# A change to a kernel

A Trainium2 kernel in Tile for eight cores. Each change is traced through the code before it is run; then its result is given, and at the end why.

## The inputs

From the reference program:

~~~python
D_MODEL = 1024
BATCH = 1
SEQ = 512
DEPTH = 2
CTX_LEN = 256
GRID_W = 64
HEAD_DIM = 64
GLA_HEADS = 4
GLA_DK = 32
GLA_DV = 64
GLA_RANK = 16
GLA_TAU = 16.0
GLA_CHUNK = 64
NAT_HEADS = 4
NAT_WIN_ROWS = 8
NAT_WIN_COLS = 16
SWA_Q_HEADS = 8
SWA_KV_HEADS = 2
SWA_WINDOW = 128
SWA_BLOCK = SWA_WINDOW
ROPE_BASE = 10000.0
N_EXPERTS = 16
EXPERT_FF = 1024
CAPACITY_FACTOR = 2
NORM_EPS = 1e-6
GLA_WIDTH = GLA_HEADS * GLA_DV
NAT_WIDTH = NAT_HEADS * HEAD_DIM
SWA_WIDTH = SWA_Q_HEADS * HEAD_DIM
MIX_WIDTH = GLA_WIDTH + NAT_WIDTH + SWA_WIDTH
KV_WIDTHS = (GLA_HEADS * GLA_DK, GLA_WIDTH, GLA_RANK, GLA_RANK, NAT_WIDTH, NAT_WIDTH, SWA_KV_HEADS * HEAD_DIM, SWA_KV_HEADS * HEAD_DIM)
Q_WIDTHS = (GLA_HEADS * GLA_DK, GLA_WIDTH, NAT_WIDTH, SWA_WIDTH)
KV_WIDTH = sum(KV_WIDTHS)
IN_WIDTH = KV_WIDTH + sum(Q_WIDTHS)
kernel_name = 'hybrid_dit_gla_natten_swa_ecmoe'
_drawn_inputs = setup_float32
def setup_float32(seed: int = 0) -> dict:
    key = jax.random.key(0)
    ks = jax.random.split(key, 18)
    def nrm(k, shape, scale):
        return jax.random.normal(k, shape, jnp.float32) * scale
    return {
        'x': nrm(ks[0], (BATCH, SEQ, D_MODEL), 1.0),
        'c': nrm(ks[1], (BATCH, D_MODEL), 1.0),
        'ctx': nrm(ks[2], (BATCH, CTX_LEN, D_MODEL), 1.0),
        'c_ctx': nrm(ks[3], (D_MODEL,), 1.0),
        'w_mod': nrm(ks[4], (DEPTH, D_MODEL, 6 * D_MODEL), 0.5 * D_MODEL ** -0.5),
        'b_mod': nrm(ks[5], (DEPTH, 6 * D_MODEL), 0.02),
        'norm_gains': 1.0 + nrm(ks[6], (DEPTH, 4, D_MODEL), 0.05),
        'w_in': nrm(ks[7], (DEPTH, D_MODEL, IN_WIDTH), D_MODEL ** -0.5),
        'w_out': nrm(ks[8], (DEPTH, MIX_WIDTH, D_MODEL), MIX_WIDTH ** -0.5),
        'gla_a_up': nrm(ks[9], (DEPTH, 2, GLA_RANK, GLA_HEADS * GLA_DK), GLA_RANK ** -0.5),
        'gla_a_bias': 1.0 + nrm(ks[10], (DEPTH, 2, GLA_HEADS * GLA_DK), 0.5),
        'gla_norm': 1.0 + nrm(ks[11], (DEPTH, GLA_DV), 0.05),
        'nat_rpb': nrm(ks[12], (DEPTH, NAT_HEADS, 2 * NAT_WIN_ROWS - 1, 2 * NAT_WIN_COLS - 1), 0.02),
        'swa_sink': nrm(ks[13], (DEPTH, SWA_Q_HEADS), 0.5),
        'w_router': nrm(ks[14], (DEPTH, D_MODEL, N_EXPERTS), D_MODEL ** -0.5),
        'w_gate': nrm(ks[15], (DEPTH, N_EXPERTS, D_MODEL, EXPERT_FF), D_MODEL ** -0.5),
        'w_up': nrm(ks[16], (DEPTH, N_EXPERTS, D_MODEL, EXPERT_FF), D_MODEL ** -0.5),
        'w_down': nrm(ks[17], (DEPTH, N_EXPERTS, EXPERT_FF, D_MODEL), EXPERT_FF ** -0.5),
    }
def setup_float32(seed=0):
    import zlib
    import numpy as np
    out = dict(_drawn_inputs(seed))
    spreads = {}
    factors = {'nat_rpb': 8.0, 'swa_sink': 8.0}
    for name, (base, spread) in spreads.items():
        noise = np.random.default_rng([zlib.crc32(name.encode()), seed]).standard_normal(out[name].shape)
        drawn = base * np.exp(spread * noise) if base else spread * noise
        out[name] = __import__('jax').numpy.asarray(drawn.astype(out[name].dtype))
    for name, factor in factors.items():
        out[name] = (out[name] * factor).astype(out[name].dtype)
    return out
def setup_inputs():
    return {k: jnp.asarray(v).astype(jnp.bfloat16) for k, v in setup_float32(0).items()}
~~~

## The kernel

This version passes the check below. Parts that the changes do not touch are left out, as marked.

~~~python
import numpy as np
import concourse.bass as bass
from concourse import mybir
F32 = mybir.dt.float32
F16 = mybir.dt.float16
BF = mybir.dt.bfloat16
ACT = mybir.ActivationFunctionType
ALU = mybir.AluOpType
AX = mybir.AxisListType
NEG = -30000.0
ALL = ("core_a", "core_b", "hbm")
GROUPS = [list(range(8))]
def input_shard_spec():
    return {
        "x": (None, ALL, None),
        "ctx": (None, ALL, None),
        "w_mod": (None, None, ALL),
        "b_mod": (None, ALL),
        "w_gate": (None, ALL, None, None),
        "w_up": (None, ALL, None, None),
        "w_down": (None, ALL, None, None),
    }
def _tables():
# ... lines 24 to 79 left out
    same = blk[:, None] == blk[None, :]
# ... lines 81 to 127 left out
    t["iota"] = np.tile(np.arange(64, dtype=np.float32), (128, 1))
# ... lines 129 to 142 left out
    def pack(parts, dt):
        n = sum(p.shape[-1] for p in parts)
        out = np.zeros((8, 128, n), dt)
        o = 0
        for p in parts:
            p = np.broadcast_to(p, (8,) + p.shape) if p.ndim == 2 else p
            out[:, :p.shape[1], o:o + p.shape[2]] = p
            o += p.shape[2]
        return out.reshape(1024, n)
# ... lines 152 to 167 left out
    return t
def kernel(tc, ins, outs):
    nc = tc.nc
    from contextlib import ExitStack
    with ExitStack() as st:
        _body(tc, nc, ins, outs, st)
def _body(tc, nc, ins, outs, st):
    V, S, PE, G = nc.vector, nc.scalar, nc.tensor, nc.gpsimd
    wp = st.enter_context(tc.sbuf_pool(name="wp", bufs=1))
    sp = st.enter_context(tc.sbuf_pool(name="sp", bufs=1))
# ... lines 178 to 182 left out
    pid = S.partition_id()
    spid = nc.sync.partition_id()
    T = _tables()
    offs = T["offs"]
    misc = px.tile([128, 512], F32, name="misc")
    turn = [0]
    def small():
        turn[0] = (turn[0] + 1) % 4
        return misc[:, 64 * turn[0]:64 * turn[0] + 64]
    def warm(n, on=None):
        for _ in range(n):
            gate(PE.matmul(misc[:, 256:512], lhsT=id16, rhs=swam[:, 0:256], start=True, stop=True), on)
    def mm(shape, dt=F32, nm="mm"):
        return pm.tile(shape, dt, name=nm, tag="mm")
    def big(shape, dt=F32, nm="big"):
        return pb.tile(shape, dt, name=nm, tag="big")
    def gate(d, on):
        if on is not None:
            tc.add_manual_dep(d.ins, on.ins.name, mybir.DependencyInfo(mybir.DependencyClass.Sync, mybir.DependencyReason.DATA), reason="pace")
    gb = sp.tile([48, 2, 128], BF, name="gb")
    bb = sp.tile([7, 2, 128], BF, name="bb")
    rb = sp.tile([120, 4, 32], BF, name="rb")
# ... lines 205 to 207 left out
    cs = sp.tile([128, 2, 8], BF, name="cs")
    nc.sync.dma_start(out=cs[:, 0, :], in_=ins["c"][0, :].rearrange("(p k) -> p k", p=128))
    nc.scalar.dma_start(out=cs[:, 1, :], in_=ins["c_ctx"][:].rearrange("(p k) -> p k", p=128))
    wms = []
    def load_mod(l, on=None):
        wm = wp.tile([128, 8, 768], BF, name=f"wm{l}", tag="wd0")
        src = ins["w_mod"][l, :, :].rearrange("(p k) n -> p k n", p=128)
        for hh in range(0, 8, 2):
            gate(nc.sync.dma_start(out=wm[:, hh:hh + 2, :], in_=src[:, hh:hh + 2, :]), on)
        wms.append(wm)
    dF16 = nc.inline_tensor(T["F16"], name="c_F16")
    dF32 = nc.inline_tensor(T["F32"], name="c_F32")
    dBF = nc.inline_tensor(T["BF"], name="c_BF")
    dMS = nc.inline_tensor(T["modsel"], name="c_MS")
    dOH = nc.inline_tensor(T["nat1h"], name="c_OH")
    x = sp.tile([96, 1024], F32, name="x")
    xb = sp.tile([96, 1024], BF, name="xb", tag="hx")
    tF16 = sp.tile([128, T["F16"].shape[1]], F16, name="tF16")
    tF32 = sp.tile([128, T["F32"].shape[1]], F32, name="tF32")
    tBF = sp.tile([128, T["BF"].shape[1]], BF, name="tBF")
    ts = sp.tile([24, 576], F16, name="ts")
    oh = sp.tile([128, 16, 64], F16, name="oh", tag="B8")
    nE = 24 + 128 + 64
    ng = ins["norm_gains"]
    load_mod(0)
    nc.scalar.dma_start(out=gb[8:24, :, :], in_=ng[:, 0:2, :].rearrange("l g (i c) -> (g i) l c", c=128))
    nc.scalar.dma_start(out=gb[32:48, :, :], in_=ng[:, 2:4, :].rearrange("l g (i c) -> (g i) l c", c=128))
    nc.scalar.dma_start(out=tF16[:, 0:nE], in_=dF16[bass.ds(pid * 128, 128), 0:nE])
    nc.scalar.dma_start(out=xb[0:64, :], in_=ins["x"][0, :, :])
    nc.scalar.dma_start(out=xb[64:96, :], in_=ins["ctx"][0, :, :])
    nc.gpsimd.dma_start(out=bb[0:6, :, :], in_=ins["b_mod"][:, :].rearrange("l (t c) -> t l c", c=128))
    nc.gpsimd.dma_start(out=rb[:, 0, 0:31], in_=ins["nat_rpb"][:, :, :, :].rearrange("l h r d -> (l h r) d"))
    nc.gpsimd.dma_start(out=ts[:], in_=dMS[:, :])
    nc.sync.dma_start(out=oh[:].rearrange("d a c -> d (a c)"), in_=dOH[:, :])
    G.tensor_copy(out=rb[:, 1:4, 0:31], in_=rb[:, 0:1, 0:31].broadcast_to([120, 3, 31]))
    def tab(name, rows=128):
        o, w = offs[name]
        if name == "modsel":
            return ts[:]
        src = tF32 if name in ("ident32", "cumf", "cumb", "rev", "slotm", "reset", "esel", "iota", "erow") else tF16
        return src[0:rows, o:o + w]
    id16, id32 = tab("ident16"), tab("ident32")
    rope, swam = tab("rope", 64), tab("swam")
    cumf, cumb, rev = tab("cumf", 96), tab("cumb", 96), tab("rev", 96)
    glam, slotm, reset = tab("glam", 96), tab("slotm"), tab("reset")
    esel, erow, iota, rsum = tab("esel", 16), tab("erow"), tab("iota"), tab("rsum")
    modsel = tab("modsel", 24).rearrange("p (t q) -> p t q", t=6)
    gsel, bsel, natsel = tab("gsel", 48), tab("bsel", 7), tab("natsel", 120)
    tiel, tiec = tBF[:, 0:560], tBF[:, 560:832]
    ones32 = sp.tile([128, 96], F32, name="ones32")
    G.memset(ones32[:], 1.0)
    eps = sp.tile([128, 1], F32, name="eps")
    V.memset(eps[:], 1e-6)
    V.tensor_copy(out=x[:], in_=xb[:])
    se = sp.tile([128, 16], F32, name="se")
    sT = sp.tile([128, 2, 8], F16, name="sT")
    csf = cs[:].rearrange("p j k -> p (j k)")
    S.activation(out=se[:], in_=csf, func=ACT.Exp, scale=-1.0)
    V.tensor_scalar(out=se[:], in0=se[:], scalar1=1.0, scalar2=None, op0=ALU.add)
    V.reciprocal(out=se[:], in_=se[:])
    V.tensor_tensor(out=sT[:].rearrange("p j k -> p (j k)"), in0=se[:], in1=csf, op=ALU.mult)
    MR = [sp.tile([24, 8, 128], F16, name=f"MR{l}") for l in range(2)]
    def make_mod(l):
        if l == 0:
            gp_, ps = mm([128, 12])[:], mm([128, 6, 2])[:]
        else:
            gp_, ps = misc[:, 256:268], misc[:, 272:284].rearrange("p (t j) -> p t j", j=2)
        PE.matmul(gp_, lhsT=gb[:, l, :], rhs=gsel, start=True, stop=True)
        mg = sp.tile([128, 12], F32, name="mg", tag="mg")
        V.tensor_copy(out=mg[:], in_=gp_)
        PE.matmul(ps.rearrange("p t j -> p (t j)"), lhsT=bb[:, l, :], rhs=bsel, start=True, stop=False)
        for k in range(8):
            for t in range(6):
                PE.matmul(ps[:, t, :], lhsT=wms[l][:, k, 128 * t:128 * t + 128], rhs=sT[:, :, k], start=False, stop=(k == 7 and t == 5))
        return ps, mg
    def share_mod(l, ps, mg):
        m32 = sp.tile([128, 12], F32, name="m32", tag="m32")
        mh = sp.tile([128, 24], F16, name="mh", tag="mh")
        V.tensor_tensor(out=m32[:], in0=ps.rearrange("p t j -> p (t j)"), in1=mg[:], op=ALU.mult)
        V.tensor_copy(out=mh[:, 0:12], in_=m32[:])
        V.tensor_tensor(out=mh[:, 12:24], in0=m32[:], in1=mh[:, 0:12], op=ALU.subtract)
        tp = mm([24, 128], F16)
        PE.transpose(tp[:], mh[:], id16)
        mrow = sp.tile([24, 128], F16, name=f"mrow{l}")
        mop = V.tensor_copy(out=mrow[:], in_=tp[:])
        with tc.collective(replica_groups=GROUPS, shared_outs=[MR[l][:]], sems=1) as cc:
            i1 = cc.remote_dma_broadcast_einops(MR[l][:], mrow[:], remote_sem=cc.sems[0], repeat="R p n -> S p R n")
            cc.wait_inc(cc.sems[0], i1, acquire=[MR[l][:]])
        return mop
    def one(shape=(128, 512)):
        return pb.tile(list(shape), F32, name="one", tag="big")
    W = {}
    def load_in(l, on=None, part=None):
        if part in (None, 0):
            W["in", l] = wp.tile([128, 8, 2336], BF, name=f"win{l}", tag="win")
        wi = W["in", l]
        src = ins["w_in"][l, :, :].rearrange("(k p) n -> p k n", p=128)
        for i, (c0, c1) in enumerate(((416, 800), (800, 1184), (0, 416), (1824, 2336), (1184, 1568), (1568, 1824))):
            if part is None or part == (0, 1, 2, 2, 3, 3)[i]:
                gate(nc.sync.dma_start(out=wi[:, :, c0:c1], in_=src[:, :, c0:c1]), on)
    def load_w(l, key, on=None, n=2):
        tg, nm, e = {"out": ("wd1", "w_out", None), "g0": ("wg0", "w_gate", 0), "u0": ("wu0", "w_up", 0), "d0": ("wd0", "w_down", 0),
                     "g1": ("win", "w_gate", 1), "u1": (None, "w_up", 1), "d1": ("wd1", "w_down", 1)}[key]
        if key == "g1":
            gu = wp.tile([128, 2, 8, 1024], BF, name=f"gu{l}", tag="win")
            W["g1", l] = gu[:, 0]
            W["u1", l] = gu[:, 1]
        elif key != "u1":
            W[key, l] = wp.tile([128, 8, 1024], BF, name=f"{key}_{l}", tag=tg)[:]
        w = W[key, l]
        src = (ins[nm][l, :, :] if e is None else ins[nm][l, e, :, :]).rearrange("(k p) n -> p k n", p=128)
        for k in range(0, 8, n):
            gate(nc.sync.dma_start(out=w[:, k:k + n, :], in_=src[:, k:k + n, :]), on)
    load_in(0, part=0)
    mrow_op = share_mod(0, *make_mod(0))
    load_in(0, mrow_op, part=1)
    nc.sync.dma_start(out=tF16[:, nE:], in_=dF16[bass.ds(spid * 128, 128), nE:])
    bias = sp.tile([128, 2, 2, 512], F16, name="bias")
    tp = mm([128, 64])
    PE.matmul(tp[:], lhsT=rb[:].rearrange("p g d -> p (g d)"), rhs=natsel, start=True, stop=True)
    rH = sp.tile([128, 2, 4, 8], F16, name="rH")
    V.tensor_copy(out=rH[:].rearrange("d h x r -> d x h r"), in_=tp[:].rearrange("d (x h r) -> d x h r", h=2, r=8))
    pss = [big([128, 2, 16, 32]) for _ in range(2)]
    for a in range(16):
        for hp in range(2):
            for b in range(4):
                PE.matmul(pss[b // 2][64 * hp:64 * hp + 64, b % 2, a, :], lhsT=oh[32 * b:32 * b + 32, a, :], rhs=rH[32 * b:32 * b + 32, hp, :, :], start=True, stop=True, tile_position=(32 * b, 64 * hp))
    bv = bias[:].rearrange("p l i (b r a) -> p b (l i) r a", b=4, r=8)
    for b in range(4):
        i_ = pss[b // 2][:, b % 2].rearrange("p a (x r) -> p x r a", r=8)
        if b % 2 == 0:
            V.tensor_copy(out=bv[:, b], in_=i_)
        else:
            S.activation(out=bv[:, b], in_=i_, func=ACT.Copy)
    qbd = sp.tile([128, 2, 2, 64], F16, name="qbd")
    G.memset(qbd[:], 0.0)
    qcbd = sp.tile([128, 2, 2, 32], F16, name="qcbd")
    G.memset(qcbd[:], 0.0)
    qsL = sp.tile([128, 2, 4, 64], F16, name="qsL")
    G.memset(qsL[:], 0.0)
    qcs = sp.tile([128, 2, 4, 32], F16, name="qcs")
    G.memset(qcs[:], 0.0)
    qb = sp.tile([128, 2, 4, 96], F32, name="qb")
    G.memset(qb[:], 0.0)
    qi = sp.tile([128, 2, 4, 96], F16, name="qi")
    G.memset(qi[:], 0.0)
    Pg = sp.tile([96, 2, 4, 96], F16, name="Pg")
    G.memset(Pg[:], 0.0)
    Wup = sp.tile([33, 2, 256], BF, name="Wup")
    G.memset(Wup[:], 0.0)
    gaT = sp.tile([33, 96], F16, name="gaT")
    G.memset(gaT[:], 1.0)
    ones = sp.tile([1, 128], F16, name="ones")
    G.memset(ones[:], 1.0)
    sinkc = sp.tile([128, 2, 4], F16, name="sinkc")
    sinkx = sp.tile([128, 2, 2], F16, name="sinkx")
    sinkr = sp.tile([1, 16], BF, name="sinkr")
    gng = sp.tile([96, 2, 64], BF, name="gng")
    wr = sp.tile([128, 2, 8, 16], BF, name="wr")
    def sink_setup():
        sps = mm([128, 2, 8])
        PE.matmul(sps[:].rearrange("p l h -> p (l h)"), lhsT=ones[:], rhs=sinkr[:], start=True, stop=True)
        for hp in range(2):
            V.tensor_copy(out=sinkc[64 * hp:64 * hp + 64], in_=sps[64 * hp:64 * hp + 64].rearrange("p l (i h) -> p l i h", h=2)[:, :, :, hp])
        for hp in range(4):
            V.tensor_copy(out=sinkx[32 * hp:32 * hp + 32], in_=sps[32 * hp:32 * hp + 32].rearrange("p l (g h) -> p l g h", h=4)[:, :, :, hp])
    def rstd_of(src, n, ncols, rows, tagp):
        r = rp.tile([rows, ncols], F32, name="rstd", tag="rstd" + tagp)
        S.activation(out=r[:], in_=src, func=ACT.Ln, scale=1.0 / n, bias=eps[0:rows, :])
        S.activation(out=r[:], in_=r[:], func=ACT.Exp, scale=-0.5)
        return r
    def sumsq(src, rows):
        junk = sp.tile([96, 1024], F16, name="junk", tag="junk")
        ss = rp.tile([96, 1], F32, name="ss", tag="ss")
        S.activation(out=junk[0:rows, :], in_=src, func=ACT.Square, accum_out=ss[0:rows, :])
        return ss
    def mod_rows(l, j, alloc=(mm, mm)):
        out = []
        for hf in range(2):
            ps = alloc[hf]([96, 512])
            for i in range(4 * hf, 4 * hf + 4):
                R_, t = divmod(8 * j + i, 6)
                last = PE.matmul(ps[:, 128 * (i - 4 * hf):128 * (i - 4 * hf) + 128], lhsT=modsel[:, t, :], rhs=MR[l][:, R_, :], start=True, stop=True)
            out.append(ps)
        return out, last
    def mods(l, ph):
        A, first = mod_rows(l, 3 * ph + 1)
        SH, _ = mod_rows(l, 3 * ph, (mm, one))
        return A, SH, first
    def mods_post(l, ph):
        GP = sp.tile([96, 1024], F16, name=f"GP{l}{ph}", tag="GP")
        ps, _ = mod_rows(l, 3 * ph + 2)
        for hf in range(2):
            S.activation(out=GP[:, 512 * hf:512 * hf + 512], in_=ps[hf][:], func=ACT.Copy)
        return GP
    HV = (slice(0, 512), slice(512, 1024))
    def rstd_bias(parts, rows, first):
        b = rp.tile([96, 1], F32, name="rb_", tag="rb_")
        V.tensor_scalar(out=b[0:rows], in0=parts[0:rows, first:first + 1], scalar1=1.0 / 1024, scalar2=1e-6, op0=ALU.mult, op1=ALU.add)
        return b
    def rstd2(parts, rows, b, second):
        q = rp.tile([96, 1], F32, name="rs_", tag="rs_")
        S.activation(out=q[0:rows], in_=parts[0:rows, second:second + 1], func=ACT.Ln, scale=1.0 / 1024, bias=b[0:rows])
        S.activation(out=q[0:rows], in_=q[0:rows], func=ACT.Exp, scale=-0.5)
        return q[0:rows]
    def sq_half(src, parts, hf, rows):
        junk = sp.tile([96, 512], F16, name="junk", tag="junk")
        return S.activation(out=junk[0:rows, :], in_=src, func=ACT.Square, accum_out=parts[0:rows, hf:hf + 1])
    def residual(ops, GP, rows, sw=1, out=None):
        parts = rp.tile([96, 2], F32, name="pa", tag="pa")
        t = sp.tile([96, 1024], F32, name="t", tag="t")
        for hf in range(2):
            sq_half(ops[hf ^ sw][0:rows, :], parts, hf ^ sw, rows)
            if hf == 1:
                b = rstd_bias(parts, rows, sw)
            V.tensor_tensor(out=t[0:rows, HV[hf]], in0=ops[hf][0:rows, :], in1=GP[0:rows, HV[hf]], op=ALU.mult)
        q = rstd2(parts, rows, b, 1 - sw)
        p2 = rp.tile([96, 2], F32, name="pa", tag="pa")
        for hf in range(2):
            d = V.scalar_tensor_tensor(out=(x if out is None else out)[0:rows, HV[hf]], in0=t[0:rows, HV[hf]], scalar=q, in1=x[0:rows, HV[hf]], op0=ALU.mult, op1=ALU.add)
        return p2, d
    def prenorm(A, SH, rows, out, parts):
        t = sp.tile([96, 1024], F32, name="t", tag="t")
        for hf in range(2):
            sq_half(x[0:rows, HV[hf]], parts, hf, rows)
            if hf == 1:
                b = rstd_bias(parts, rows, 0)
            V.tensor_tensor(out=t[0:rows, HV[hf]], in0=x[0:rows, HV[hf]], in1=A[hf][0:rows, :], op=ALU.mult)
        q = rstd2(parts, rows, b, 1)
        for hf in range(2):
            V.scalar_tensor_tensor(out=out[0:rows, HV[hf]], in0=t[0:rows, HV[hf]], scalar=q, in1=SH[hf][0:rows, :], op0=ALU.mult, op1=ALU.add)
        return q
    def make_router(l):
        at = mm([128, 2, 8, 2])
        for i, sec in enumerate((4, 3)):
            for k in range(8):
                R_, t = divmod(8 * sec + k, 6)
                PE.matmul(at[:, i, k, :], lhsT=MR[l][:, R_, :], rhs=modsel[:, t, 0:96:64], start=True, stop=True)
        asb = sp.tile([128, 2, 8, 2], F32, name="asb", tag="asb")
        V.tensor_copy(out=asb[:], in_=at[:])
        WA = sp.tile([128, 2, 8, 2, 16], F32, name="WA", tag="WA")
        for i in range(2):
            for j in range(2):
                G.tensor_tensor(out=WA[:, i, :, j, :], in0=wr[:, l, :, :], in1=asb[:, i, :, j].unsqueeze(2).broadcast_to([128, 8, 16]), op=ALU.mult)
        return WA
    def router_cst(WA):
        cp = mm([96, 2, 16])
        for k in range(8):
            PE.matmul(cp[:], lhsT=ones32[:, 0:96], rhs=WA[:, 1, k, :, :], start=(k == 0), stop=(k == 7))
        cst = sp.tile([96, 16], F32, name="cst", tag="cst")
        V.tensor_copy(out=cst[0:64], in_=cp[0:64, 0, :])
        V.tensor_copy(out=cst[64:96], in_=cp[64:96, 1, :])
        return cst
    for l in range(2):
        two = l == 0
        rows = 96 if two else 64
        if l == 0:
            A, SH, first = mods(0, 0)
            gate(nc.sync.dma_start(out=tF32[:], in_=dF32[bass.ds(spid * 128, 128), :]), first)
            load_in(0, first, part=2)
            for d in range(2):
                gate(nc.gpsimd.dma_start(out=Wup[16 * d:16 * d + 16, :, 128 * d:128 * d + 128], in_=ins["gla_a_up"][:, d, :, :].rearrange("l r n -> r l n")), mrow_op)
            gate(nc.gpsimd.dma_start(out=Wup[32:33, :, :], in_=ins["gla_a_bias"][:, :, :].rearrange("l d n -> l (d n)").unsqueeze(0)), mrow_op)
            gate(nc.gpsimd.dma_start(out=sinkr[:], in_=ins["swa_sink"][:, :].rearrange("l h -> (l h)").unsqueeze(0)), mrow_op)
            gate(nc.gpsimd.dma_start(out=gng[:], in_=ins["gla_norm"][:, :].unsqueeze(0).broadcast_to([96, 2, 64])), mrow_op)
            for ll in range(2):
                gate(nc.gpsimd.dma_start(out=wr[:, ll, :, :], in_=ins["w_router"][ll, :, :].rearrange("(k p) e -> p k e", p=128)), mrow_op)
        wi = W["in", l]
        h16 = sp.tile([96, 1024], F16, name="h16", tag="h16")
        if l == 0:
            parts = rp.tile([96, 2], F32, name="pa", tag="pa")
        prenorm(A, SH, 96, h16, parts)
        tp = mm([128, 8, 96], F16)
        hT = sp.tile([128, 8, 96], F16, name="hT", tag="hT")
        for hf in range(2):
            for k in range(4 * hf, 4 * hf + 4):
                PE.transpose(tp[:, k, :], h16[:, 128 * k:128 * k + 128], id16[0:96, 0:96])
            o_, i_ = hT[:, 4 * hf:4 * hf + 4, :].rearrange("p k t -> p (k t)"), tp[:, 4 * hf:4 * hf + 4, :].rearrange("p k t -> p (k t)")
            if hf == 0:
                S.activation(out=o_, in_=i_, func=ACT.Copy)
            else:
                V.tensor_copy(out=o_, in_=i_)
        def proj(c0, n):
            ps = mm([96, 512])
            for k in range(8):
                PE.matmul(ps[:, 0:n], lhsT=hT[:, k, :], rhs=wi[:, k, c0:c0 + n], start=(k == 0), stop=(k == 7))
            return ps
        k16 = sp.tile([96, 384], F16, name="k16", tag="k16")
        v16 = sp.tile([96, 384], F16, name="v16", tag="v16")
        q16 = sp.tile([96, 768], F16, name="q16", tag="h16")
        def do_rope(dst, ps, c0, nh):
            src = ps[0:64, c0:c0 + 64 * nh]
            tt = sp.tile([64, 2, 512], F16, name="tt", tag="t")
            t1, t2 = tt[:, 0, :], tt[:, 1, :]
            n = 64 * nh
            cos = rope[:, 0:64].unsqueeze(1).broadcast_to([64, nh, 64])
            V.tensor_tensor(out=t1[:, 0:n].rearrange("p (h d) -> p h d", h=nh), in0=src.rearrange("p (h d) -> p h d", h=nh), in1=cos, op=ALU.mult)
            s4 = src.rearrange("p (h x d) -> p h x d", x=4, d=16)
            o4 = t2[:, 0:n].rearrange("p (h x d) -> p h x d", x=4, d=16)
            for y in range(2):
                for ax in range(2):
                    sn = rope[:, 64 + 32 * ax + 16 * y:64 + 32 * ax + 16 * y + 16].unsqueeze(1).broadcast_to([64, nh, 16])
                    V.tensor_tensor(out=o4[:, :, 2 * ax + y, :], in0=s4[:, :, 2 * ax + 1 - y, :], in1=sn, op=ALU.mult)
            if nh == 8:
                V.tensor_tensor(out=dst, in0=t1.rearrange("p (w i d) -> p w i d", w=2, d=64), in1=t2.rearrange("p (w i d) -> p w i d", w=2, d=64), op=ALU.add)
            else:
                V.tensor_tensor(out=dst, in0=t1[:, 0:n], in1=t2[:, 0:n], op=ALU.add)
        ps = proj(928, 256)
        do_rope(k16[0:64, 256:384], ps, 0, 2)
        S.activation(out=k16[64:96, 256:384], in_=ps[64:96, 0:128], func=ACT.Copy)
        S.activation(out=v16[:, 256:384], in_=ps[:, 128:256], func=ACT.Copy)
        ps = proj(416, 512)
        V.tensor_copy(out=k16[:, 0:256], in_=ps[:, 0:256])
        S.activation(out=v16[:, 0:256], in_=ps[:, 256:512], func=ACT.Copy)
        ps = proj(0, 416)
        gk = sp.tile([96, 128], F32, name="gk", tag="gk")
        ga = sp.tile([96, 32], F32, name="ga", tag="ga")
        gv16 = sp.tile([96, 256], F16, name="gv16", tag="gv16")
        V.tensor_copy(out=gk[:], in_=ps[:, 0:128])
        V.tensor_copy(out=ga[:], in_=ps[:, 384:416])
        S.activation(out=gv16[:], in_=ps[:, 128:384], func=ACT.Copy)
        kT = sp.tile([128, 3, 96], F16, name="kT", tag="junk")
        tp = mm([128, 3, 96], F16)
        for i in range(3):
            PE.transpose(tp[:, i, :], k16[:, 128 * i:128 * i + 128], id16[0:96, 0:96])
        kop = V.tensor_copy(out=kT[:].rearrange("p h t -> p (h t)"), in_=tp[:].rearrange("p h t -> p (h t)"))
        KT = sp.tile([128, 8, 288], F16, name="KT", tag="B9")
        VV = sp.tile([128, 6, 384], F16, name="VV", tag="C4")
        VL, VC = VV[:, 0:4, :], VV[:, 4:6, :]
        with tc.collective(replica_groups=GROUPS, shared_outs=[KT[:], VV[:]], sems=3) as cc:
            i1 = cc.remote_dma_broadcast_einops(KT[:], kT[:].rearrange("p h t -> p (h t)"), remote_sem=cc.sems[0], repeat="R d f -> S d R f")
            i2 = cc.remote_dma_broadcast_einops(VL, v16[0:64, :], remote_sem=cc.sems[1], repeat="R (b a) f -> S (R a) b f", sizes={"a": 16})
            i3 = cc.remote_dma_broadcast_einops(VC, v16[64:96, :], remote_sem=cc.sems[2], repeat="R (b a) f -> S (R a) b f", sizes={"a": 16})
            if l == 0:
                load_in(0, kop, part=3)
                nc.sync.dma_start(out=tBF[:], in_=dBF[:, :])
            cc.wait_inc(cc.sems[0], i1, acquire=[KT[:]])
            cc.wait_inc(cc.sems[1], i2, acquire=[VL])
            cc.wait_inc(cc.sems[2], i3, acquire=[VC])
        tp = mm([32, 96])
        PE.transpose(tp[:], ga[:], id32[0:96, 0:96])
        V.tensor_copy(out=gaT[0:32, :], in_=tp[:])
        bg = big([128, 1024])
        zp, rps = bg[0:96, 0:256], bg[0:96, 512:768]
        PE.matmul(zp, lhsT=gaT[:], rhs=Wup[:, l, :], start=True, stop=True)
        la = sp.tile([96, 256], F32, name="la", tag="lA")
        lt = sp.tile([96, 256], F32, name="lt", tag="lt")
        S.activation(out=lt[:], in_=zp, func=ACT.Abs)
        S.activation(out=lt[:], in_=lt[:], func=ACT.Exp, scale=-1.0)
        S.activation(out=lt[:], in_=lt[:], func=ACT.Ln, bias=1.0)
        V.scalar_tensor_tensor(out=la[:], in0=zp, scalar=0.0, in1=lt[:], op0=ALU.min, op1=ALU.subtract)
        for d in range(2):
            PE.matmul(rps[:, 128 * d:128 * d + 128], lhsT=rev[:, 96 * d:96 * d + 96], rhs=la[:, 128 * d:128 * d + 128], start=True, stop=True)
        ekd = sp.tile([96, 2, 128], F32, name="ekd", tag="eg")
        S.activation(out=ekd[:].rearrange("p d k -> p (d k)"), in_=rps, func=ACT.Exp)
        kd = sp.tile([96, 2, 128], F16, name="kd", tag="kd")
        V.tensor_tensor(out=kd[:], in0=ekd[:], in1=gk[:].unsqueeze(1).broadcast_to([96, 2, 128]), op=ALU.mult)
        bg = big([128, 1024])
        cps, stp = bg[:, 0:388].rearrange("p (d f) -> p d f", d=2), bg[:, 512:768].rearrange("p (s f) -> p s f", s=4)
        for d, cm in ((0, cumf), (1, cumb)):
            PE.matmul(cps[:, d, :], lhsT=la[:, 128 * d:128 * d + 128], rhs=cm, start=True, stop=True)
        E4 = sp.tile([128, 4, 2, 96], F32, name="E4", tag="mlo")
        e1, e2, e2p, e2m = (E4[:, i_] for i_ in range(4))
        S.activation(out=e1[:], in_=cps[:, :, 0:96], func=ACT.Exp)
        V.tensor_scalar(out=e2[:], in0=cps[:, :, 96:192], scalar1=-80.0, scalar2=80.0, op0=ALU.max, op1=ALU.min)
        S.activation(out=e2p[:], in_=e2[:], func=ACT.Exp)
        S.activation(out=e2m[:], in_=e2[:], func=ACT.Exp, scale=-1.0)
        smsg = sp.tile([128, 264], F16, name="smsg", tag="smsg")
        for d in range(2):
            for kd_i, (r0, r1) in enumerate(((0, 64), (64, 96))):
                for h in range(4):
                    PE.matmul(stp[32 * h:32 * h + 32, 2 * d + kd_i, :], lhsT=kd[r0:r1, d, 32 * h:32 * h + 32], rhs=gv16[r0:r1, 64 * h:64 * h + 64], start=True, stop=True, tile_position=(r0, 32 * h))
        V.tensor_copy(out=smsg[:, 0:256], in_=stp.rearrange("p s f -> p (s f)"))
        shi = smsg[:, 256:260].rearrange("p (d k) -> p d k", d=2)
        slo = smsg[:, 260:264].rearrange("p (d k) -> p d k", d=2)
        V.tensor_scalar(out=shi, in0=cps[:, :, 192:194], scalar1=NEG, scalar2=None, op0=ALU.max)
        V.scalar_tensor_tensor(out=slo, in0=cps[:, :, 192:194], scalar=NEG, in1=shi, op0=ALU.max, op1=ALU.subtract)
        GS = sp.tile([128, 8, 264], F16, name="GS", tag="B8")
        with tc.collective(replica_groups=GROUPS, shared_outs=[GS[:]], sems=1) as cc:
            i1 = cc.remote_dma_broadcast_einops(GS[:], smsg[:], remote_sem=cc.sems[0], repeat="R d f -> S d R f")
            cc.wait_inc(cc.sems[0], i1, acquire=[GS[:]])
        if l == 0:
            sink_setup()
        qsv = q16[:, 256:768].rearrange("p (i w d) -> p w i d", i=4, w=2)
        ps = proj(1824, 512)
        qr = sp.tile([96, 512], F16, name="qr", tag="la")
        S.activation(out=qr[:], in_=ps[:, 0:512], func=ACT.Copy)
        do_rope(qsv[0:64], qr, 0, 8)
        if two:
            G.tensor_copy(out=qsv[64:96], in_=qr[64:96, :].rearrange("p (w i d) -> p w i d", w=2, d=64))
        else:
            G.memset(q16[64:96, 256:768], 0.0)
        ps = proj(1184, 128)
        gq = sp.tile([96, 128], F32, name="gq", tag="gq")
        V.tensor_scalar(out=gq[:], in0=ps[:, 0:128], scalar1=float(32 ** -0.5), scalar2=None, op0=ALU.mult)
        tps = mm([128, 4, 96], F16)
        for i in range(4):
            PE.transpose(tps[:, i, :], q16[:, 256 + 128 * i:384 + 128 * i], id16[0:96, 0:96])
        for hp in range(2):
            p_ = slice(64 * hp, 64 * hp + 64)
            V.tensor_scalar(out=qsL[p_, hp], in0=tps[p_, :, 0:64], scalar1=0.125, scalar2=None, op0=ALU.mult)
            if two:
                V.tensor_scalar(out=qcs[p_, hp], in0=tps[p_, :, 64:96], scalar1=0.125, scalar2=None, op0=ALU.mult)
        gw = sp.tile([96, 256], F32, name="gw", tag="gw")
        pg = {}
        def p_nat():
            pg["n"] = proj(1568, 256)
        def p_natq():
            S.activation(out=q16[:, 0:256], in_=pg["n"][:, 0:256], func=ACT.Copy)
        def p_natT():
            tp = pg["t"] = mm([128, 2, 96], F16)
            for i in range(2):
                PE.transpose(tp[:, i, :], q16[:, 128 * i:128 * i + 128], id16[0:96, 0:96])
        def p_natc():
            tp = pg["t"]
            for hp in range(2):
                p_ = slice(64 * hp, 64 * hp + 64)
                V.tensor_scalar(out=qbd[p_, :, hp, :], in0=tp[p_, :, 0:64], scalar1=0.125, scalar2=None, op0=ALU.mult)
                if two:
                    V.tensor_scalar(out=qcbd[p_, :, hp, :], in0=tp[p_, :, 64:96], scalar1=0.125, scalar2=None, op0=ALU.mult)
        def p_gate(k0, k1):
            if k0 == 0:
                pg["g"] = mm([96, 512])
            for k in range(k0, k1):
                PE.matmul(pg["g"][:, 0:256], lhsT=hT[:, k, :], rhs=wi[:, k, 1312:1568], start=(k == 0), stop=(k == 7))
        def p_silu():
            ps = pg["g"]
            eg = sp.tile([96, 256], F32, name="eg", tag="eg")
            S.activation(out=eg[:], in_=ps[:, 0:256], func=ACT.Exp, scale=-1.0)
            S.activation(out=eg[:], in_=eg[:], func=ACT.Ln, bias=1.0)
            S.activation(out=eg[:], in_=eg[:], func=ACT.Exp, scale=-1.0)
            pg["e"] = eg
        def p_gw():
            V.tensor_tensor(out=gw[:], in0=pg["g"][:, 0:256], in1=pg["e"][:], op=ALU.mult)
            G.tensor_tensor(out=gw[:].rearrange("p (h d) -> p h d", h=4), in0=gw[:].rearrange("p (h d) -> p h d", h=4), in1=gng[:, l, :].unsqueeze(1).broadcast_to([96, 4, 64]), op=ALU.mult)
        kqT = sp.tile([128, 2, 96], F32, name="kqT", tag="kqT")
        ktl = sp.tile([128, 2, 96], F32, name="ktl", tag="ktl")
        gm = glam.rearrange("p (d h i) -> p d h i", d=2, h=4)
        def l_transpose():
            tp = mm([128, 2, 96])
            PE.transpose(tp[:, 0, :], gk[:], id32[0:96, 0:96])
            PE.transpose(tp[:, 1, :], gq[:], id32[0:96, 0:96])
            V.tensor_copy(out=kqT[:], in_=tp[:])
            V.tensor_tensor(out=ktl[:], in0=e2m[:], in1=kqT[:, 0:1, :].broadcast_to([128, 2, 96]), op=ALU.mult)
        def l_queries():
            for h in range(4):
                G.tensor_tensor(out=qb[32 * h:32 * h + 32, :, h, :], in0=e2p[32 * h:32 * h + 32, :, :], in1=kqT[32 * h:32 * h + 32, 1:2, :].broadcast_to([32, 2, 96]), op=ALU.mult)
            for h in range(4):
                G.tensor_tensor(out=qi[32 * h:32 * h + 32, :, h, :], in0=e1[32 * h:32 * h + 32, :, :], in1=kqT[32 * h:32 * h + 32, 1:2, :].broadcast_to([32, 2, 96]), op=ALU.mult)
        l_transpose()
        l_queries()
        WA = make_router(l)
        def l_scores(d):
            ps = mm([96, 4, 96])
            PE.matmul(ps[0:64, :, 0:64], lhsT=ktl[:, d, 0:64], rhs=qb[:, d, :, 0:64], start=True, stop=True)
            if two:
                PE.matmul(ps[64:96, :, 64:96], lhsT=ktl[:, d, 64:96], rhs=qb[:, d, :, 64:96], start=True, stop=True)
            V.tensor_tensor(out=Pg[0:64, d, :, 0:64], in0=ps[0:64, :, 0:64], in1=gm[0:64, d, :, :], op=ALU.mult)
            if two:
                V.tensor_tensor(out=Pg[64:96, d, :, 64:96], in0=ps[64:96, :, 64:96], in1=gm[64:96, d, :, 0:32], op=ALU.mult)
        mixT = sp.tile([128, 8, 96], F16, name="mixT", tag="hT")
        KTv = KT[:].rearrange("d r (i t) -> d r i t", i=3)
        def keys(i, p_, lat):
            return KTv[p_, :, i, 0:64 if lat else 96].rearrange("d r (b a) -> d b r a", a=16) if lat else KTv[p_, :, i, 64:96].rearrange("d r (b a) -> d b r a", a=16)
        every = slice(0, 128)
        tiles = [("s", 0), ("s", 1), ("s", 2), ("s", 3)] + [("cs", 0), ("cs", 1)] * two + [("n", 0), ("n", 1)] + [("cn", 0)] * two
        nt = len(tiles)
        D = [{} for _ in range(nt)]
# ... lines 676 to 702 left out
        def t_max(j):
            d = D[j]
            d["nm"] = rp.tile([128, 1], F32, name="nm", tag="nm")
            V.tensor_reduce(out=d["nm"][:], in_=d["ps"][:, 0:d["n"]], axis=AX.X, op=ALU.max, negate=True)
        def t_exp(j):
            d = D[j]
            d["P"] = rp.tile([128, 769], F16, name="P", tag="P")
            d["sm"] = rp.tile([128, 1], F32, name="sm", tag="sm")
            S.activation(out=d["P"][:, 0:d["n"]], in_=d["ps"][:, 0:d["n"]], func=ACT.Exp, bias=d["nm"][:], scale=1.0, accum_out=d["sm"][:])
        def t_norm(j):
            d = D[j]
            sm, P = d["sm"], d["P"]
            V.reciprocal(out=sm[:], in_=sm[:])
            V.tensor_scalar(out=P[:, 0:d["nk"]], in0=P[:, 0:d["nk"]], scalar1=sm[:], scalar2=None, op0=ALU.mult)
        def t_transpose(j):
            d = D[j]
            d["tp"] = mm([128, 6, 128], F16)
            for b in range(d["nk"] // 128):
                PE.transpose(d["tp"][:, b, :], d["P"][:, 128 * b:128 * b + 128], id16)
        def t_copy(j):
            d = D[j]
            d["PT"] = rp.tile([128, 6, 128], F16, name="PT", tag="PT")
            nb = d["nk"] // 128
            S.activation(out=d["PT"][:, 0:nb].rearrange("p b q -> p (b q)"), in_=d["tp"][:, 0:nb].rearrange("p b q -> p (b q)"), func=ACT.Copy)
        def t_out(j):
# ... lines 728 to 730 left out
            PT = d["PT"]
# ... lines 732 to 743 left out
        def t_mix(j):
            kind, i = tiles[j]
            op = D[j]["op"]
            if kind in ("s", "n"):
                V.tensor_copy(out=mixT[:, (4 + i) if kind == "s" else (2 + i), 0:64], in_=op)
            else:
                t0 = 4 + 2 * i if kind == "cs" else 2
                V.tensor_copy(out=mixT[:, t0:t0 + 2, 64:96], in_=op.rearrange("p (i q) -> p i q", i=2))
        g = {}
        nk = 2 if two else 1
        def g_weights():
            S4 = sp.tile([128, 4, 8], F32, name="S4", tag="S4")
            come = V.tensor_tensor(out=S4[:], in0=GS[:, :, 256:260].rearrange("p r c -> p c r"), in1=GS[:, :, 260:264].rearrange("p r c -> p c r"), op=ALU.add)
            vv = sp.tile([128, 4, 16], F32, name="vv", tag="vv")
            sv = slotm.rearrange("p (m t s) -> p m t s", m=2, t=4)
            V.tensor_tensor(out=vv[:].rearrange("p (k d) s -> p k (d s)", k=2), in0=S4[:].rearrange("p c r -> p (c r)").unsqueeze(1).broadcast_to([128, 2, 32]), in1=sv[:, 0, :, :].rearrange("p (k d) s -> p k (d s)", k=2), op=ALU.mult)
            vi = sp.tile([128, 4, 16], F32, name="vi", tag="vi")
            V.tensor_tensor_scan(out=vi[:].rearrange("p t s -> p (t s)"), data0=reset, data1=vv[:].rearrange("p t s -> p (t s)"), initial=0.0, op0=ALU.mult, op1=ALU.add)
            wv = g["wv"] = sp.tile([128, 4, 16], F32, name="wv", tag="wv")
# ... lines 763 to 770 left out
        def g_prod(d):
            if d == 0:
                g["lat"] = sp.tile([128, 2, 16, 64], F16, name="prl", tag="t")
                if two:
                    g["ctx"] = sp.tile([128, 2, 8, 64], F16, name="prc", tag="mhi")
            for hf in range(2):
                c = 2 * d + (1 if (hf == 0) == (d == 0) else 0)
                (V if two or d == 0 else G).tensor_tensor(out=g["lat"][:, d, 8 * hf:8 * hf + 8, :], in0=GS[:, :, 64 * c:64 * c + 64], in1=g["wv"][:, d, 8 * hf:8 * hf + 8].unsqueeze(2).broadcast_to([128, 8, 64]), op=ALU.mult)
            if two:
                c = 2 * d + 1
                G.tensor_tensor(out=g["ctx"][:, d], in0=GS[:, :, 64 * c:64 * c + 64], in1=g["wv"][:, 2 + d, 8 * d:8 * d + 8].unsqueeze(2).broadcast_to([128, 8, 64]), op=ALU.mult)
        def g_comb():
            cb = g["cb"] = mm([128, 2, 2, 64])
            for s_ in range(16):
                PE.matmul(cb[:, 0], lhsT=id16, rhs=g["lat"][:, :, s_, :], start=(s_ == 0), stop=(s_ == 15))
            if two:
                for s_ in range(8):
                    PE.matmul(cb[:, 1], lhsT=id16, rhs=g["ctx"][:, :, s_, :], start=(s_ == 0), stop=(s_ == 7))
        def g_diag():
            sb = g["sb"] = sp.tile([128, 2, 2, 64], F16, name="sbd", tag="sbd")
            S.activation(out=sb[:, 0:nk], in_=g["cb"][:, 0:nk], func=ACT.Copy)
        def g_inter():
            ip = g["ip"] = mm([96, 256])
            for h in range(4):
                for k_, (r0, r1) in enumerate(((0, 64), (64, 96))[0:nk]):
                    for d in range(2):
                        PE.matmul(ip[r0:r1, 64 * h:64 * h + 64], lhsT=qi[:, d, h, r0:r1], rhs=g["sb"][:, k_, d, :], start=(d == 0), stop=False, skip_group_check=True)
                for d in range(2):
                    PE.matmul(ip[0:rows, 64 * h:64 * h + 64], lhsT=Pg[0:rows, d, h, 0:rows], rhs=gv16[0:rows, 64 * h:64 * h + 64], start=False, stop=d == 1, skip_group_check=True)
        def g_sq():
            osq = g["osq"] = sp.tile([96, 256], F32, name="osq", tag="la")
            S.activation(out=osq[0:rows], in_=g["ip"][0:rows], func=ACT.Square)
            gt = g["gt"] = sp.tile([96, 256], F32, name="gt", tag="lt")
            V.tensor_tensor(out=gt[0:rows], in0=g["ip"][0:rows], in1=gw[0:rows], op=ALU.mult)
            oss = g["oss"] = sp.tile([96, 4], F32, name="oss", tag="oss")
            V.tensor_reduce(out=oss[0:rows], in_=osq[0:rows].rearrange("p (h d) -> p h d", h=4), axis=AX.X, op=ALU.add)
            g["r"] = rstd_of(oss[0:rows, :], 64, 4, rows, "g")
        def g_norm():
            gmix = g["gmix"] = sp.tile([96, 256], F16, name="gmix", tag="gmix")
            V.tensor_tensor(out=gmix[0:rows].rearrange("p (h d) -> p h d", h=4), in0=g["gt"][0:rows].rearrange("p (h d) -> p h d", h=4), in1=g["r"][:].unsqueeze(2).broadcast_to([rows, 4, 64]), op=ALU.mult)
        def g_mixT():
            tp = mm([128, 2, 96], F16)
            for i in range(2):
                PE.transpose(tp[:, i, 0:rows], g["gmix"][0:rows, 128 * i:128 * i + 128], id16[0:rows, 0:rows])
            V.tensor_copy(out=mixT[:, 0:2, 0:rows], in_=tp[:, :, 0:rows])
        yo = {}
        def w_out(k, first=False, last=False):
            if first:
                yo["p"] = [one([96, 512]), one([96, 512])]
            for hf in range(2):
                PE.matmul(yo["p"][hf][0:rows, :], lhsT=mixT[:, k, 0:rows], rhs=W["out", l][:, k, 512 * hf:512 * hf + 512], start=first, stop=last)
        g0 = 3
        ET = mybir.EngineType
        with tc.manual_schedule(engines={ET.PE, ET.Activation, ET.DVE}):
            for it in range(nt + 3):
# ... lines 826 to 859 left out
                if it == nt + 1:
                    GP = mods_post(l, 0)
# ... lines 862 to 895 left out
        A, SH, _ = mods(l, 1)
        if two:
            mod1 = make_mod(1)
        hx = sp.tile([96, 1024], F16, name="hx", tag="hx")
        tpb = big([128, 8, 128])
        xT = sp.tile([128, 8, 96], F32, name="xT", tag="mhi")
# ... lines 902 to 909 left out
        lp = sp.tile([96, 16], F32, name="lp", tag="lp")
        for j, (r0, r1) in enumerate(((0, 64), (64, 96))[0:2 if two else 1]):
            V.scalar_tensor_tensor(out=lp[r0:r1], in0=lq[r0:r1, j, :], scalar=q[r0:r1], in1=cst[r0:r1], op0=ALU.mult, op1=ALU.add)
        nm = rp.tile([96, 1], F32, name="nmr", tag="nmr")
        sm = rp.tile([96, 1], F32, name="smr", tag="smr")
        aff = sp.tile([96, 16], F32, name="aff", tag="aff")
        V.tensor_reduce(out=nm[0:rows], in_=lp[0:rows, :], axis=AX.X, op=ALU.max, negate=True)
        ai = S.activation(out=aff[0:rows], in_=lp[0:rows, :], func=ACT.Exp, bias=nm[0:rows], scale=1.0, accum_out=sm[0:rows])
        with tc.issue_after(ai.ins):
            S.preload_act_table_set("silu_and_others")
        V.reciprocal(out=sm[0:rows], in_=sm[0:rows])
# ... lines 921 to 923 left out
        affT = sp.tile([16, rows], F32, name=f"affT{l}", tag="affT")
        V.tensor_copy(out=affT[:], in_=tp[:, 0:rows])
        AT = sp.tile([16, 8, rows], F32, name=f"AT{l}", tag="mlo")
        HL = sp.tile([128, 4, 1024], F16, name="HL", tag="B9")
        HC = sp.tile([128, 2, 1024], F16, name="HC", tag="C4")
        nbt = 6 if two else 4
        AC = sp.tile([128, nbt, 16], F32, name=f"AC{l}", tag="AC")
# ... lines 931 to 947 left out
        am = sp.tile([128, nbt, 2, 16], F32, name=f"am{l}", tag="am")
        acolt = sp.tile([128, nbt, 2], F32, name=f"acol{l}", tag="acol")
        a16t = sp.tile([128, nbt, 2], F16, name=f"a16{l}", tag="a16")
# ... lines 951 to 957 left out
        for kind, nb, cap, ntok, tie in groups:
            b0 = 0 if kind == 0 else 4
            acol, a16 = acolt[:, b0:b0 + nb, :], a16t[:, b0:b0 + nb, :]
            rank = sp.tile([128, 2, 4], F32, name="rank", tag=f"rank{kind}")
            sel = sp.tile([128, 2, 4, cap], F16, name="sel", tag=["la", "kd"][kind])
            Sel[kind] = (acol, a16, rank, sel)
        rowps = {}
        def rows_of(e):
            for kind, nb, cap, ntok, tie in groups:
                t0, tpc = (64, 32) if kind else (0, 64)
                rowp = rowps[e, kind] = mm([128, 512]) if e == 1 else one()
                PE.matmul(rowp[:, 0:ntok], lhsT=esel[:, e:e + 1].broadcast_to([16, 128]), rhs=AT[:, :, t0:t0 + tpc], start=True, stop=True)
        def select(e):
            for kind, nb, cap, ntok, tie in groups:
                t0 = 0 if kind == 0 else 64
                tpc = 64 if kind == 0 else 32
                acol, a16, rank, sel = Sel[kind]
                pad = 16 * (nb - 1)
                rowp = rowps[e, kind]
                for b in range(nb):
                    junk = rp.tile([128, 512], F16, name="jk", tag="P")
                    V.scalar_tensor_tensor(out=junk[:, 0:ntok], in0=rowp[:, 0:ntok], scalar=acol[:, b, e:e + 1], in1=tie[:, pad - 16 * b:pad - 16 * b + ntok], op0=ALU.subtract, op1=ALU.is_gt, accum_out=rank[:, e, b:b + 1])
                for b in range(nb):
                    (G if e == 1 and kind == 0 else V).tensor_scalar(out=sel[:, e, b, :], in0=iota[:, 0:cap], scalar1=rank[:, e, b:b + 1], scalar2=None, op0=ALU.is_equal)
        sgA = sp.tile([128, 512], F16, name="sgA", tag="eg")
        sgB = sp.tile([96, 256], F16, name="sgB", tag="gq")
        gcA = sp.tile([128, 1], F32, name="gcA", tag="gcA")
        gcB = sp.tile([96, 1], F32, name="gcB", tag="gcB")
        ysA = sp.tile([128, 1024], F16, name="ysA", tag="ysb")
        ysB = sp.tile([96, 1024], F16, name="ysB", tag="h16")
        if not two:
            yT = sp.tile([128, 8, 2, 64], F16, name="yT", tag="t")
        if two:
            gate(G.memset(sgB[32:64, :], 0.0), sc1)
            gate(G.memset(ysB[32:64, :], 0.0), sc1)
        def place(e, kind):
            return (64 * e, 64, sgA, gcA, ysA) if kind == 0 else (64 - 64 * e, 32, sgB, gcB, ysB)
        def gather(e):
            xsT = sp.tile([128, 8, ns], F16, name=f"xsT{l}{e}", tag=["mhi", "hT"][e])
            first = None
            for kp in range(2):
                xp = mm([128, 4, ns])
                for kk in range(4):
                    k = 4 * kp + kk
                    for kind, nb, cap, ntok, tie in groups:
                        H = HL if kind == 0 else HC
# ... lines 1004 to 1010 left out
        def slots(e):
            for kind, nb, cap, ntok, tie in groups:
                r0, n, sg_, gc, ys = place(e, kind)
                gp = mm([128, 1])
                tp = mm([128, 512], F16)
                acol, a16, rank, sel = Sel[kind]
                for b in range(nb):
                    PE.matmul(gp[r0:r0 + cap, :], lhsT=sel[:, e, b, :], rhs=a16[:, b, e:e + 1], start=(b == 0), stop=(b == nb - 1))
                for b in range(nb):
                    PE.transpose(tp[r0:r0 + cap, 128 * b:128 * b + 128], sel[:, e, b, :], id16)
                V.tensor_copy(out=gc[r0:r0 + cap, :], in_=gp[r0:r0 + cap, :])
                V.tensor_copy(out=sg_[r0:r0 + cap, 0:128 * nb], in_=tp[r0:r0 + cap, 0:128 * nb])
        def expert(e, xsT, mid):
            pad = two and e == 1
            M = 128 if pad else ns
            m0 = 0 if two or e == 0 else 64
            hid = (sp if e == 1 else rp).tile([128, 8, M], F16, name=f"hid{l}{e}", tag="junk" if e == 1 else "P")
            if pad:
                G.memset(hid[:, :, 32:64], 0.0)
            for fg in range(2):
# ... lines 1031 to 1038 left out
                sg = rp.tile([128, 4, ns], F32, name=f"sg{l}", tag="PT")
# ... lines 1040 to 1089 left out
        if two:
            load_in(1)
        last = expert(0, xs0, lambda: slots(0))
        with tc.issue_after(last.ins):
            S.preload_act_table_set("natural_log_exp_and_others")
        YL = sp.tile([128, 4, 1024], F16, name="YL", tag="B8")
        YC = sp.tile([128, 2, 1024], F16, name="YC", tag="t")
        RL = sp.tile([128, 4, 1024], F16, name="RL", tag="B9")
        RC = sp.tile([128, 2, 1024], F16, name="RC", tag="C4")
# ... lines 1099 to 1102 left out
        for hf in range(2):
            for kind, b in pieces:
                Y, sg_, ys = (YC, sgB, ysB) if kind else (YL, sgA, ysA)
                sc = mm([128, 512]) if hf == 0 or j % 2 else one()
                PE.matmul(sc[:], lhsT=sg_[:, 128 * b:128 * b + 128], rhs=ys[:, HV[hf]], start=True, stop=True)
                onact = j not in (4, 6, 8, 10) if two else j % 2 == 0
# ... lines 1109 to 1113 left out
        with tc.collective(replica_groups=GROUPS, shared_outs=so, sems=2 * len(kinds)) as cc:
            inc = [0] * 4
            for hf in range(2):
                for kind, b in pieces:
                    Y, R_ = (YC, RC) if kind else (YL, RL)
# ... lines 1119 to 1124 left out
        GP = mods_post(l, 1)
# ... lines 1126 to 1129 left out
        for hf in range(2):
            for kind, b in pieces:
                R_, rs, r0, n, nb = (RC, rsc, 64, 32, 2) if kind else (RL, rsl, 0, 64, 4)
                m_ = PE.matmul(yp[hf][r0:r0 + n, :], lhsT=rs[:, b, :], rhs=R_[:, b, 512 * hf:512 * hf + 512], start=(b == 0), stop=(b == nb - 1))
                first = first or m_
        if l == 1:
            xo = sp.tile([64, 1024], BF, name="xo", tag="h16")
        parts, upd = residual(yp, GP, rows, 0, None if two else xo)
        if two:
            load_w(1, "out", upd)
            A, SH, _ = mods(1, 0)
    XO = sp.tile([128, 2, 4, 512], BF, name="XO", tag="B8")
# ... lines 1142 to 1146 left out
    for hf in range(2):
        nc.sync.dma_start(out=ov[0:64, :, HV[hf]], in_=XO[0:64, hf])
        nc.scalar.dma_start(out=ov[64:128, :, HV[hf]], in_=XO[64:128, hf])
~~~

## The check

Each version is built for the chip and then run in the instruction-level simulator with its race detector on. The run must end, and the outputs must be finite and agree with the reference within bounds. A version can fail by a data race, a semaphore race, a deadlock, NaN or inf, wrong values, a read of memory that it has not written, or a refusal by the build. The simulator fills memory that was never written with NaN and refuses most reads of bytes that still belong to an earlier tile. Tile gives a tile its slot at its first write; tiles of one tag take their slots in the order in which the code first writes them, while other ready work may be reordered; a deadlock over slots is found when the kernel is built.

## Change 1, to the kernel above

~~~diff
--- before.py
+++ after.py
@@ -302,8 +302,8 @@
             W["in", l] = wp.tile([128, 8, 2336], BF, name=f"win{l}", tag="win")
         wi = W["in", l]
         src = ins["w_in"][l, :, :].rearrange("(k p) n -> p k n", p=128)
-        for i, (c0, c1) in enumerate(((416, 800), (800, 1184), (0, 416), (1824, 2336), (1184, 1568), (1568, 1824))):
-            if part is None or part == (0, 1, 2, 2, 3, 3)[i]:
+        for i, (c0, c1) in enumerate(((416, 800), (800, 1184), (0, 416), (1184, 1312), (1824, 2336), (1312, 1824))):
+            if part is None or part == (0, 1, 2, 2, 2, 3)[i]:
                 gate(nc.sync.dma_start(out=wi[:, :, c0:c1], in_=src[:, :, c0:c1]), on)
     def load_w(l, key, on=None, n=2):
         tg, nm, e = {"out": ("wd1", "w_out", None), "g0": ("wg0", "w_gate", 0), "u0": ("wu0", "w_up", 0), "d0": ("wd0", "w_down", 0),
@@ -470,9 +470,7 @@
             gate(nc.gpsimd.dma_start(out=Wup[32:33, :, :], in_=ins["gla_a_bias"][:, :, :].rearrange("l d n -> l (d n)").unsqueeze(0)), mrow_op)
             gate(nc.gpsimd.dma_start(out=sinkr[:], in_=ins["swa_sink"][:, :].rearrange("l h -> (l h)").unsqueeze(0)), mrow_op)
             gate(nc.gpsimd.dma_start(out=gng[:], in_=ins["gla_norm"][:, :].unsqueeze(0).broadcast_to([96, 2, 64])), mrow_op)
-            for ll in range(2):
-                gate(nc.gpsimd.dma_start(out=wr[:, ll, :, :], in_=ins["w_router"][ll, :, :].rearrange("(k p) e -> p k e", p=128)), mrow_op)
-        wi = W["in", l]
+            wi = W["in", l]
         h16 = sp.tile([96, 1024], F16, name="h16", tag="h16")
         if l == 0:
             parts = rp.tile([96, 2], F32, name="pa", tag="pa")
@@ -540,7 +538,9 @@
             i3 = cc.remote_dma_broadcast_einops(VC, v16[64:96, :], remote_sem=cc.sems[2], repeat="R (b a) f -> S (R a) b f", sizes={"a": 16})
             if l == 0:
                 load_in(0, kop, part=3)
-                nc.sync.dma_start(out=tBF[:], in_=dBF[:, :])
+                gate(nc.sync.dma_start(out=tBF[:], in_=dBF[:, :]), kop)
+                for ll in range(2):
+                    gate(nc.gpsimd.dma_start(out=wr[:, ll, :, :], in_=ins["w_router"][ll, :, :].rearrange("(k p) e -> p k e", p=128)), kop)
             cc.wait_inc(cc.sems[0], i1, acquire=[KT[:]])
             cc.wait_inc(cc.sems[1], i2, acquire=[VL])
             cc.wait_inc(cc.sems[2], i3, acquire=[VC])
~~~

### Trace

1. The diff, in order.
 - `load_in`: six column ranges of tile `win{l}` (pool `wp`, tag `"win"`) are re-cut, with part list `(0, 1, 2, 2, 2, 3)`.
 - Layer setup: two `wr` DMAs leave the `if l == 0:` block, and `wi = W["in", l]` moves from the loop body into that block.
 - K/V collective: the `tBF` DMA gains a gate on `kop`, and the two `wr` DMAs appear there on the gpsimd queue, gated on `kop`.

2. Do the re-cut ranges still cover the tile? Sorted, they are 0–416, 416–800, 800–1184, 1184–1312, 1312–1824, 1824–2336, summing to 416+384+384+128+512+512 = 2336. Part 0 writes 416–800, part 1 writes 800–1184, part 2 writes 0–416, 1184–1312 and 1824–2336, and part 3 writes 1312–1824. For layer 1, `part is None` takes all six. No gap or overlap exists.

3. Are the layer 0 readers all after their writers? `proj(928, 256)` reads 928–1184 (part 1), `proj(416, 512)` reads parts 0 and 1, and `proj(0, 416)` reads part 2. `proj(1824, 512)` and `proj(1184, 128)` also read part 2. `p_gate` reads 1312–1568 and `p_nat` reads 1568–1824, both part 3. Part 3 is issued in the K/V collective, ahead of both in the code, so tracked dependencies order these reads.

4. Does `wr` arrive before use? The `wr` writes now stand in the collective block under `l == 0`. The printed reader is `make_router`, called at `WA = make_router(l)` after that block. Both layers `ll` are filled at layer 0. The write precedes the read in the code, under the same name and full shape `[128, 2, 8, 16]`. The DMA is DRAM to SBUF without a cast, legal on gpsimd.

5. Can the gates on `kop` form a cycle? `kop` is the vector copy into `kT`. It needs the `proj` results and transposes, which need columns 416–1184 only among these loads. Neither `tBF` nor `wr` feeds `kop`. The gates point backwards in the code, and nothing that `kop` waits for, slots included, needs the gated loads, so no loop comes from them.

6. What does `wi` name on each trip? Trip `l = 0`: the block runs and `wi` is `W["in", 0]`, tile `win0`. Trip `l = 1`: the block is skipped, so `_body`'s `wi` keeps `win0`. The assignment `wi = W["in", l]` inside `load_in` is local to that function and cannot change it. `proj` and `p_gate` close over `_body`'s `wi`, so layer 1 multiplies `hT` by `win0[:, k, c0:c0 + n]`. Tile `win1`, filled by `load_in(1)`, has no printed reader.

7. Which tiles share that slot? Pool `wp` has `bufs=1`, and tag `"win"` is used by `win0`, then `gu0` (`load_w` key `"g1"`, name `gu{l}`), then `win1`. The call lines for key `"g1"` are left out, but that branch is what makes `W["g1", l]` and `W["u1", l]`, the second expert's weights. `win1` certainly asks for the same slot at the printed `if two: load_in(1)`.

8. When may `win0` give up the slot? A tile's release depends on all its accessors, and these now include layer 1's `proj` and `p_gate` matmuls. The slot therefore stays with `win0` until layer 1 has projected. With one slot, the next tile of the tag cannot make its first write before that release.

9. Can layer 1 project without that next tile? Its `hT` comes from `prenorm` on `x`, updated by `parts, upd = residual(yp, GP, rows, 0, None if two else xo)` at the end of layer 0. There `yp` sums the returned rows `RL` and `RC`, gathered from both experts' outputs (`place(e, kind)` puts expert 1 in rows of `ysA` and `ysB`). Expert 1 needs `gu0`. The chain is: `gu0` first write → release of `win0` → layer 1 projections → layer 0 residual → expert 1 → `gu0`. That closes a cycle.

10. Could this instead end as wrong values from stale weights? Layer 1 would multiply by layer 0's weights, still whole in `win0`, as step 6 says, but only if the build got past the cycle in step 9. A refused stale read would need the slot to change hands while a `win0` access is outstanding, which the release rule in step 8 prevents. The cycle comes before any wrong number.

11. Weighing: the range split, the gates and the moved `wr` loads close. The narrowed scope of `wi` is certain on every schedule: it holds the only `"win"` slot across work that needs it. The forecast is a slot deadlock, found at build; a read of a reused tile is the less likely form.

Verdict before the run: it deadlocks (chance of passing: 2 in 100).

### Result

The version deadlocked.

~~~text
concourse.bass_interp.DeadlockException: Deadlock detected!
Tile gu0_788 (needed by I-789, InstDMACopy from kernel.py::320) is waiting for a slot of tag 'win' of pool 'wp' (bufs=1); all of that tag's slots are held by win0_162.
Tile RL_1857 (needed by I-1895, InstRemoteDMABroadcastHostgenTriggerAnt from kernel.py::1114) is waiting for a slot of tag 'B9' of pool 'sp' (bufs=1); all of that tag's slots are held by HL_1272.
Tile RC_1858 (needed by I-1895, InstRemoteDMABroadcastHostgenTriggerAnt from kernel.py::1114) is waiting for a slot of tag 'C4' of pool 'sp' (bufs=1); all of that tag's slots are held by HC_1273.
If the tiles on a line above must be live at the same time, raise bufs= for their tag or give some of them another tag.
Core 0, ins I-1433, InstMatmult from kernel.py::1038 deadlocked waiting for instruction I-789, InstDMACopy from kernel.py::320 to complete in instruction I-1433
Core 0, ins I-1434, InstMatmult from kernel.py::1038 deadlocked waiting for instruction I-789, InstDMACopy from kernel.py::320 to complete in instruction I-1434
Core 0, ins I-1434, InstMatmult from kernel.py::1038 deadlocked waiting for instruction I-1433, InstMatmult from kernel.py::1038 to start in instruction I-1434
Core 0, ins I-1435, InstMatmult from kernel.py::1038 deadlocked waiting for instruction I-1434, InstMatmult from kernel.py::1038 to start in instruction I-1435
Core 0, ins I-1438, InstMatmult from kernel.py::1038 deadlocked waiting for instruction I-791, InstDMACop
~~~

## Trying a fix

Step 9 found this cycle: `gu0_788`, needed by I-789, waits for tag `win` of pool `wp` (bufs=1), held by `win0_162`. The fault is the indentation of `wi = W["in", l]`, fixed at layer 0. The repair must rebind `wi` on each trip. The `RL_1857`/`HL_1272` and `RC_1858`/`HC_1273` lines likely follow from the stalled expert matmuls; the message is cut.

~~~diff
--- before.py
+++ after.py
@@ -471,5 +471,5 @@
             gate(nc.gpsimd.dma_start(out=sinkr[:], in_=ins["swa_sink"][:, :].rearrange("l h -> (l h)").unsqueeze(0)), mrow_op)
             gate(nc.gpsimd.dma_start(out=gng[:], in_=ins["gla_norm"][:, :].unsqueeze(0).broadcast_to([96, 2, 64])), mrow_op)
-            wi = W["in", l]
+        wi = W["in", l]
         h16 = sp.tile([96, 1024], F16, name="h16", tag="h16")
         if l == 0:
~~~

With `wi` rebound on each trip, layer 1 reads `win1`, so `win0` is released after layer 0's projections and `gu0` can take the slot. The six ranges still sum to 2336 columns, and `wr` is written before `make_router` reads it. The remaining risk is a fault hidden behind the deadlock: the moved `wr` and `tBF` loads stand inside the collective block and gain a gate on `kop`. `load_in` part 3 already has that form there, so the risk is small. Chance of passing: 93 in 100.

The patched version passed the check.

The run confirms that rebinding `wi` on every trip ends the deadlock, and that nothing hidden behind it fails the check; the patched version was not run on a chip. The patch cures the fault and gives up nothing of the re-cut ranges, the gates or the moved `wr` loads. The try's word that the `RL_1857` and `RC_1858` waits likely follow from the stalled expert matmuls rests partly on left-out lines; the pass agrees with it.

## Why change 1 failed

The rule that decides the case is Tile's: a tile is released only after all its accessors, and with one slot the tag's next tile waits for that release before its first write. Before the change, `wi = W["in", l]` stood in the loop body, so each layer's projections read that layer's own tile. The accessors of `win0` then ended with layer 0's projections, ahead of the expert stage that needs the slot.

On a chip. The build stops while the instructions are being ordered, so no program exists and nothing reaches a chip.

The trace in hindsight. The forecast was right, and by the true cause. Step 6 decided it: on the second trip "the block is skipped, so `_body`'s `wi` keeps `win0`". Steps 7 to 9 then gave the slot chain. Step 7 left open where key `"g1"` is loaded, those calls being left out; the message settles that `gu0` asks for the slot. Step 9 leaned on the partly unprinted `expert`; the stalled matmuls I-1433 and I-1434 bear it out. Step 10's doubt about stale weights is settled too, since ordering stopped first. The `B9` and `C4` waits were not foreseen. The patched version passed with the ranges, gates and moved loads as the change wrote them, which bears out steps 2 to 5 for the check.

To carry over. When an edit re-indents an assignment in a per-layer loop, check what the name holds on the next trip, and whether a stale tile then keeps the slot of a `bufs=1` tag that later tiles need.
